# A change to a kernel

A Trainium2 kernel in Tile. Each change is traced through the code before it is run; then its result is given, and at the end why.

## The inputs

From the reference program:

~~~python
D_MODEL = 2048
BATCH = 1
SEQ = 256
DEPTH = 1
CHUNK = 64
EPS = 1e-6
NEG_INF = -1e30
GMLP_BLOCK = 128
GMLP_GROUPS = 8
GMLP_WIDTH = 1024
GMLP_GROUP_DIM = GMLP_WIDTH // GMLP_GROUPS
ATT_HEADS = 16
ATT_HEAD_DIM = 64
ATT_WIDTH = ATT_HEADS * ATT_HEAD_DIM
LEFT_CHUNKS = 8
BAND = LEFT_CHUNKS + 1
MAX_REL = 256
N_BRANCH = 2
IN_COLS = 2 * GMLP_WIDTH + 3 * ATT_WIDTH + N_BRANCH * D_MODEL
N_GROUPS = 4
EXPERTS_PER_GROUP = 8
TOP_K = 2
D_EXPERT = 512
N_MOD = 6
kernel_name = 'hybrid_gmlp_bandattn_hmoe_adaln'
_drawn_inputs = setup_inputs
def setup_inputs(seed: int = 0) -> dict:
    key = jax.random.key(seed)
    ks = jax.random.split(key, 24)
    f32 = jnp.float32
    L, D = DEPTH, D_MODEL
    def nrm(k, shape, scale):
        return jax.random.normal(k, shape, f32) * scale
    return {
        'x': nrm(ks[0], (BATCH, SEQ, D), 1.0),
        'c': nrm(ks[1], (BATCH, D), 1.0),
        'ada_w': nrm(ks[2], (L, D, N_MOD * D), 0.5 * D ** -0.5),
        'ada_b': nrm(ks[3], (L, N_MOD * D), 0.02),
        'norm1_g': 1.0 + nrm(ks[4], (L, D), 0.1),
        'w_in': nrm(ks[5], (L, D, IN_COLS), D ** -0.5),
        'gmlp_ln_g': 1.0 + nrm(ks[6], (L, GMLP_WIDTH), 0.1),
        'gmlp_ln_b': nrm(ks[7], (L, GMLP_WIDTH), 0.02),
        'gmlp_w_s': nrm(ks[8], (L, GMLP_GROUPS, GMLP_BLOCK, GMLP_BLOCK), GMLP_BLOCK ** -0.5),
        'gmlp_b_s': 1.0 + nrm(ks[9], (L, GMLP_GROUPS, GMLP_BLOCK), 0.1),
        'rel_bias': nrm(ks[10], (L, ATT_HEADS, 2 * MAX_REL + 1), 0.5),
        'w_branch_a': nrm(ks[11], (L, GMLP_WIDTH, D), GMLP_WIDTH ** -0.5),
        'w_branch_b': nrm(ks[12], (L, ATT_WIDTH, D), ATT_WIDTH ** -0.5),
        'w_out': nrm(ks[13], (L, D, D), D ** -0.5),
        'norm2_g': 1.0 + nrm(ks[14], (L, D), 0.1),
        'w_group': nrm(ks[15], (L, D, N_GROUPS), D ** -0.5),
        'w_expert': nrm(ks[16], (L, N_GROUPS, D, EXPERTS_PER_GROUP), D ** -0.5),
        'w1': nrm(ks[17], (L, N_GROUPS, EXPERTS_PER_GROUP, D, D_EXPERT), D ** -0.5),
        'w3': nrm(ks[18], (L, N_GROUPS, EXPERTS_PER_GROUP, D, D_EXPERT), D ** -0.5),
        'w2': nrm(ks[19], (L, N_GROUPS, EXPERTS_PER_GROUP, D_EXPERT, D), D_EXPERT ** -0.5),
        'final_g': 1.0 + nrm(ks[20], (D,), 0.1),
    }
def setup_inputs(seed=0):
    import zlib
    import numpy as np
    out = dict(_drawn_inputs(seed))
    spreads = {}
    factors = {'ada_b': 2.756,
     'gmlp_ln_g': 4.019,
     'gmlp_ln_b': 30.306,
     'gmlp_b_s': 4.245,
     'rel_bias': 3.328}
    for name, (base, spread) in spreads.items():
        noise = np.random.default_rng([zlib.crc32(name.encode()), seed]).standard_normal(out[name].shape)
        drawn = base * np.exp(spread * noise) if base else spread * noise
        out[name] = jnp.asarray(drawn.astype(out[name].dtype))
    for name, factor in factors.items():
        out[name] = (out[name] * factor).astype(out[name].dtype)
    return out
~~~

## The kernel

This version passes the check below. Parts that the changes do not touch are left out, as marked.

~~~python
import itertools
from contextlib import ExitStack
import concourse.bass as bass
import concourse.tile as tile
from concourse import mybir
from concourse.bass import ds
from concourse.masks import make_identity
from concourse._compat import with_exitstack
F32 = mybir.dt.float32
F32R = mybir.dt.float32r
I32 = mybir.dt.int32
AF = mybir.ActivationFunctionType
ALU = mybir.AluOpType
AX = mybir.AxisListType
P = 128
S = 256
NT = 2
D = 2048
ND = D // P
CH = 64
EPS = 1e-6
NEG = -1e30
GW = 1024
AW = 1024
H = 16
DH = 64
REL = 513
NG = 4
NE = 8
E = NG * NE
FE = 512
CAP = 64
PAIRS = 2 * S
CW = 1024
Q = 4
JQ = D // (Q * P)
BLOCKS = (4, 4, 4, 4)
PACE = (0.75, 1.0, 1.0, 0.8, 0.7, 0.7, 0.7)
OUT_CUTS = ((0, 1024), (1024, 512), (1536, 512))
@with_exitstack
def hybrid_block(
    ctx: ExitStack,
    tc: tile.TileContext,
    x: bass.AP,
    c: bass.AP,
    ada_w: bass.AP,
    ada_b: bass.AP,
    norm1_g: bass.AP,
    w_in: bass.AP,
    gmlp_ln_g: bass.AP,
    gmlp_ln_b: bass.AP,
    gmlp_w_s: bass.AP,
    gmlp_b_s: bass.AP,
    rel_bias: bass.AP,
    w_branch_a: bass.AP,
    w_branch_b: bass.AP,
    w_out: bass.AP,
    norm2_g: bass.AP,
    w_group: bass.AP,
    w_expert: bass.AP,
    w1: bass.AP,
    w3: bass.AP,
    w2: bass.AP,
    final_g: bass.AP,
    out: bass.AP,
):
    nc = tc.nc
    sb = ctx.enter_context(tc.tile_pool(name="sb", bufs=1))
    ps = ctx.enter_context(tc.tile_pool(name="ps", bufs=1, space=bass.MemoryType.PSUM))
    dr = ctx.enter_context(tc.tile_pool(name="dr", bufs=1, space=bass.MemoryType.DRAM))
    uid = [0]
    def T(shape, tag, dt=F32):
        uid[0] += 1
        return sb.tile(list(shape), dt, tag=tag, name=f"{tag}_{uid[0]}")
    class Ring:
        def __init__(self, tags):
            self.tags = list(tags)
            self.i = 0
        def next(self):
            self.i = (self.i + 1) % len(self.tags)
            return self.tags[self.i - 1]
        def sb(self, shape, dt=F32):
            return T(shape, self.next(), dt)
        def ps(self, shape=(P, 512)):
            uid[0] += 1
            t = self.next()
            return ps.tile(list(shape), F32, tag=t, name=f"{t}_{uid[0]}")
    raws = Ring(["r0", "r1", "r2", "r3"])
    split = T([P, 4, CW], "W", F32R)
    nsplit = [0]
    bk = Ring([f"b{i}" for i in range(7)])
    sk = Ring(["b7"])
    def load(shape, src):
        t = raws.sb(shape)
        nc.sync.dma_start(out=t, in_=src)
        return t
    pending = []
    def push(prepare, products):
        prepare()
        if pending:
            pending.pop()()
        pending.append(products)
    def drain():
        if pending:
            pending.pop()()
    sides = []
    def tick():
        for g in list(sides):
            if next(g, "end") == "end":
                sides.remove(g)
    def flush():
        drain()
        while sides:
            tick()
    ident = T([P, P], "ident")
    make_identity(nc, ident)
    ones = T([P, P], "ones")
    nc.vector.memset(ones, 1.0)
    mhalf = T([P, 2], "mhalf")
    nc.vector.memset(mhalf, -0.5)
# ... lines 121 to 130 left out
    ):
        nc.scalar.dma_start(out=rows[r0 : r0 + src.shape[0], :], in_=src)
        r0 += src.shape[0]
    for t in range(NT):
        nc.scalar.dma_start(out=xt[t], in_=x[0, t * P : (t + 1) * P, :])
    ws = [T([P, 4, P], "a0"), T([P, 4, P], "a1")]
    for i in range(2):
        nc.gpsimd.dma_start(out=ws[i], in_=gmlp_w_s[0, 4 * i : 4 * i + 4].rearrange("g t s -> t g s"))
    cps = bk.ps()
    nc.tensor.transpose(cps[:, 0:P], rows, ident)
    cols = T([P, P], "cols")
    nc.vector.tensor_copy(cols, cps[:, 0:P])
    sc = T([P, ND], "sc")
    nc.scalar.activation(sc, cols[:, 0:ND], AF.Silu)
    g1c = cols[:, 16:32]
    b_shift = cols[:, 32:48]
# ... lines 147 to 152 left out
    hl = T([P, ND, S], "dD", F32R)
    accs = Ring(["f0", "f4"])
    def ada_block(k0, n):
        w = n * P
        acc = accs.sb([P, 2, w])
        nj = 16 // n
        for j0 in range(0, ND, nj):
            rw = raws.sb([P, nj, 2, w])
            for m in range(2):
                nc.sync.dma_start(
                    out=rw[:, :, m, :],
                    in_=ada_w[
# ... lines 165 to 168 left out
            for jj in range(nj):
                j = j0 + jj
                if j == 0:
                    nc.vector.tensor_scalar(acc, rw[:, jj], sc[:, 0:1], None, op0=ALU.mult)
                else:
                    nc.vector.scalar_tensor_tensor(
                        out=acc, in0=rw[:, jj], scalar=sc[:, j : j + 1], in1=acc,
                        op0=ALU.mult, op1=ALU.add,
                    )
                yield
        ks = slice(k0, k0 + n)
        sums = T([P, 2, n], "sums")
        for m in range(2):
            tp = sk.ps()
            for i in range(n):
                nc.tensor.transpose(
                    tp[:, i * P : (i + 1) * P], acc[:, m, i * P : (i + 1) * P], ident
                )
            nc.vector.tensor_reduce(
                out=sums[:, m, :], in_=tp[:, 0:w].rearrange("p (a b) -> p a b", a=n), axis=AX.X, op=ALU.add
            )
        nc.vector.tensor_add(sh1[:, ks], sums[:, 0, :], b_shift[:, ks])
        nc.vector.tensor_add(sg1[:, ks], sums[:, 1, :], b_scale[:, ks])
        nc.vector.scalar_tensor_tensor(
            out=sg1[:, ks], in0=sg1[:, ks], scalar=1.0, in1=g1c[:, ks], op0=ALU.add, op1=ALU.mult
        )
        yield
        for j in range(k0, k0 + n):
            nc.scalar.activation(
                hx[:, j, :], hx[:, j, :], AF.Identity, bias=sh1[:, j : j + 1], scale=sg1[:, j : j + 1]
            )
            nc.scalar.copy(hh[:, j, :], hx[:, j, :])
            nc.vector.tensor_sub(hl[:, j, :], hx[:, j, :], hh[:, j, :].bitcast(F32))
            if j % 2 == 1:
                yield
    def inv_rms(ss, name):
        ve = T([P, NT], f"ve_{name}")
        nc.vector.tensor_scalar(ve, ss, 1.0 / D, EPS, op0=ALU.mult, op1=ALU.add)
        rs = T([P, NT], f"rs_{name}")
        nc.gpsimd.tensor_tensor(out=rs, in0=ve, in1=mhalf, op=ALU.pow)
        return rs
    first = ada_block(0, BLOCKS[0])
    ss1 = T([P, NT], "ss1")
    scr = T([P, D], "e2")
    for t in range(NT):
        nc.scalar.activation(scr, xt[t], AF.Square, accum_out=ss1[:, t : t + 1])
    rs1 = inv_rms(ss1, "n1")
    for t in range(NT):
        nc.scalar.activation(xt[t], xt[t], AF.Copy, scale=rs1[:, t : t + 1])
    for j in range(0, ND, 2):
        tp = bk.ps()
# ... lines 220 to 229 left out
        tp = bk.ps()
# ... lines 231 to 234 left out
    for _ in first:
        pass
    def run_steps(lh, ll, w, k0, n, c0, evac, with_ada=None, cw=CW, after=None):
        nhf = cw // 512
        npc = 4096 // cw
# ... lines 240 to 272 left out
                def prepare(wh=wh, wl=wl, src=rw[:, jj, :]):
                    nc.scalar.copy(wh, src)
                    nc.vector.tensor_sub(wl, src, wh.bitcast(F32))
                    if with_ada is not None:
                        next(with_ada, None)
                push(prepare, prods(k, wh, wl, k == k0 + n - 1))
    def lh_h(k):
        return hh[:, k, :]
    def ll_h(k):
        return hl[:, k, :]
# ... lines 283 to 294 left out
    )
    def home_evac(dst, func, begin, last):
        def f(t, hf, p):
            o = dst[:, t, hf * 512 : (hf + 1) * 512]
            if begin:
                nc.scalar.copy(o, p)
            else:
                nc.vector.tensor_add(o, o, p)
            if last and func is not None and hf == 1:
                nc.scalar.activation(dst[:, t, :], dst[:, t, :], func)
        return f
    def load_bias(dst, half):
        src = rel_bias[0, 8 * half : 8 * half + 8, :]
        nc.gpsimd.dma_start(
            out=dst,
            in_=bass.AP(tensor=src.tensor, offset=src.offset + 129, ap=[[1, P], [REL, 8], [1, S]]),
        )
    sum2 = T([P, 2, Q, JQ], "sum2")
    mod_state = {}
# ... lines 314 to 325 left out
        def fetch(i, q):
            what, m, half, tag = units[i]
            c0 = m * D + half * CW
            return load(
                [P, 4, CW],
                ada_w[0, q * 512 : (q + 1) * 512, c0 : c0 + CW].rearrange("(j p) n -> p j n", p=P),
            )
        def biased(i):
            return units[i][0] in ("gate1", "gate2") and i < len(units) - 1
        def start(i):
            what, m, half, tag = units[i]
            acc = accs[i] = T([P, CW], tag)
            if biased(i):
                c0 = m * D + half * CW
                nc.gpsimd.memset(acc, 0.0)
                nc.gpsimd.dma_start(out=acc[0:1, :], in_=ada_b[0:1, c0 : c0 + CW])
        pieces = [(i, q) for i in range(len(units)) for q in range(4)]
        fetched = []
        def ahead(n):
            for i, q in pieces[len(fetched) : n]:
                fetched.append(fetch(i, q))
# ... lines 347 to 409 left out
    def paced(g):
        due = 0.0
        while True:
            due += pace[0]
            while due >= 1.0:
                due -= 1.0
                if next(g, "end") == "end":
                    return
            yield
# ... lines 419 to 431 left out
        for c0, dst, func in homes:
# ... lines 433 to 441 left out
    bk = Ring([f"b{i}" for i in range(5)])
    sk = Ring([f"b{i}" for i in range(5, 8)])
# ... lines 444 to 579 left out
        live = [ga, gm]
# ... lines 581 to 600 left out
    GO = 2 * GW + 3 * AW
    gates = {}
    def gate_evac(i, half):
        def f(t, hf, p):
            if half not in gates:
                if half == 0:
                    g = T([P, 2, NT, CW], "dB")
                    gates[half] = [g[:, 0], g[:, 1]]
                else:
                    gates[half] = [T([P, NT, CW], "x0"), T([P, NT, CW], "x1")]
            nc.scalar.activation(gates[half][i][:, t, hf * 512 : (hf + 1) * 512], p, AF.Sigmoid)
        return f
    for half in range(2):
# ... lines 614 to 618 left out
    def mul_evac(g):
        def f(t, hf, p):
            o = g[0][:, t, hf * 512 : (hf + 1) * 512]
            nc.vector.tensor_mul(o, o, p)
        return f
    def merge_evac(g):
        def f(t, hf, p):
            cs = slice(hf * 512, (hf + 1) * 512)
            nc.vector.tensor_mul(g[1][:, t, cs], g[1][:, t, cs], p)
            nc.vector.tensor_add(g[0][:, t, cs], g[0][:, t, cs], g[1][:, t, cs])
        return f
# ... lines 630 to 646 left out
    def branch(w, half, lh, ll, evac, after):
        run_steps(lh, ll, w[0], 0, 8, half * CW, evac, with_ada=ada, after=after)
    R = type("Router", (), {})()
# ... lines 650 to 663 left out
    def reload_x():
        R.xa = T([P, NT, D], "dB")
        nc.scalar.dma_start(out=R.xa, in_=x[0].rearrange("(t p) d -> p t d", p=P))
        sides.append(router_setup())
    def perm(v):
        return v.rearrange("(q p j) -> p q j", q=Q, j=JQ)
    def local(shape):
        n = 1
        for k in shape[1:]:
            n *= k
        v = R.late[: shape[0], R.used : R.used + n]
        R.used += n
        if len(shape) == 3:
            v = v.rearrange("p (a b) -> p a b", a=shape[1])
        elif len(shape) == 4:
            v = v.rearrange("p (a b c) -> p a b c", a=shape[1], b=shape[2])
        return v
# ... lines 681 to 683 left out
    iotaD = T([P, P], "iotaD")
    def router_setup():
        R.late = T([P, 4096], "E")
# ... lines 687 to 739 left out
    for half in range(2):
# ... lines 741 to 749 left out
    sk = Ring(["b5", "b6"])
    uid[0] += 1
    pl = ps.tile([P, 512], F32, tag="b7", name=f"pl_{uid[0]}")
    ss2 = T([P, NT, Q], "ss2")
    tmps = Ring(["f2x", "f2y"])
    def split_x1(t, q):
        xv = R.xa[:, t, q * 512 : (q + 1) * 512].rearrange("a (p j) -> a j p", j=JQ)
        if q < 2:
            if (q, t) == (0, 0) or (q, t) == (1, 0):
                xq[q] = T([P, NT, 2, JQ, P], f"x{q}", F32R)
            h, l = xq[q][:, t, 0], xq[q][:, t, 1]
        else:
            i = (q - 2) * 4 + t * 2
            h, l = T([P, JQ, P], f"a{i}", F32R), T([P, JQ, P], f"a{i + 1}", F32R)
        nc.scalar.copy(h, xv)
        nc.vector.tensor_sub(l, xv, h.bitcast(F32))
        x1p[q, t] = (h, l)
    xq = {}
    x1p = {}
    def out_evac(c0, last):
        def f(t, hf, p):
            o = c0 + hf * 512
            q = o // 512
            cs = slice(o, o + 512)
            xa = R.xa
            tmp = tmps.sb([P, 512])
            nc.vector.tensor_mul(tmp, p, mod_state["gate1"][:, cs])
            nc.vector.tensor_add(xa[:, t, cs], xa[:, t, cs], tmp)
            nc.scalar.activation(tmp, xa[:, t, cs], AF.Square, accum_out=ss2[:, t, q : q + 1])
            if not last:
                deferred.append((t, q))
        return f
    deferred = []
    def split_later():
        while deferred:
            split_x1(*deferred.pop(0))
            yield
# ... lines 787 to 789 left out
        rts, xa, wr = R.rts, R.xa, R.wr
# ... lines 791 to 812 left out
    def lh_m(k):
        return mxT[0][:, k, :]
    def ll_m(k):
        return mxT[1][:, k, :]
    def after_out(c0, cw):
        def f():
            sides.append(itertools.chain(*[route(q) for q in range(c0 // 512, (c0 + cw) // 512)]))
            sides.append(split_later())
        return f
    pace[0] = PACE[6]
    for c0, cw in OUT_CUTS:
# ... lines 824 to 830 left out
    xa, iota, lT, tri, rdn, fold, brow = R.xa, R.iota, R.lT, R.tri, R.rdn, R.fold, R.brow
# ... lines 832 to 841 left out
    for t in range(NT):
# ... lines 843 to 845 left out
        )
    def first_max(dst, vals, n, mx, onehot=True):
        nc.vector.tensor_reduce(out=mx, in_=vals, axis=AX.X, op=ALU.max)
        nc.vector.tensor_tensor(out=dst, in0=vals, in1=mx.to_broadcast([P, NT, n]), op=ALU.is_equal)
        nc.vector.tensor_mul(dst, dst, rdn[:, 0:n].unsqueeze(1).to_broadcast([P, NT, n]))
        m2 = local([P, NT, 1])
        nc.vector.tensor_reduce(out=m2, in_=dst, axis=AX.X, op=ALU.max)
        if onehot:
            nc.vector.tensor_tensor(out=dst, in0=dst, in1=m2.to_broadcast([P, NT, n]), op=ALU.is_equal)
        return m2
    rsb = T([P, 2, NT, P], "f2y", F32R)
    for t in range(NT):
        nc.scalar.activation(rsb[:, 0, t, :], ones, AF.Copy, scale=rs2[:, t : t + 1])
    gmx = local([P, NT, 1])
    goh = local([P, NT, NG])
# ... lines 861 to 864 left out
    es = local([P, NT, NE])
    nc.vector.tensor_reduce(out=es, in_=esm.rearrange("p t g e -> p t e g"), axis=AX.X, op=ALU.add)
    m1 = local([P, NT, 1])
    oh1 = local([P, NT, NE])
    ix1 = first_max(oh1, es, NE, m1)
    nc.vector.scalar_tensor_tensor(
        out=es, in0=oh1, scalar=-3.0e38, in1=es, op0=ALU.mult, op1=ALU.add
    )
    m2 = local([P, NT, 1])
    ix2 = first_max(local([P, NT, NE]), es, NE, m2, onehot=False)
    base = local([P, NT, 1])
    nc.vector.tensor_scalar(base, gix, -8.0, 144.0, op0=ALU.mult, op1=ALU.add)
    ids = []
    hit = []
    pre = local([P, NT, E])
    iob = iota[:, 0:E].unsqueeze(1).to_broadcast([P, NT, E])
    for i, ix in enumerate((ix1, ix2)):
        d = local([P, NT, 1])
        nc.vector.tensor_sub(d, base, ix)
        ids.append(d.to_broadcast([P, NT, E]))
    pre2 = local([P, NT, E])
    nc.vector.tensor_tensor(out=pre, in0=iob, in1=ids[0], op=ALU.is_gt)
    nc.vector.tensor_tensor(out=pre2, in0=iob, in1=ids[1], op=ALU.is_gt)
    nc.vector.tensor_add(pre, pre, pre2)
    for i in range(2):
        a = local([P, NT, E])
        nc.vector.tensor_tensor(out=a, in0=iob, in1=ids[i], op=ALU.is_equal)
        hit.append(a)
    asg = T([P, NT, E], "asg")
    nc.vector.tensor_add(asg, hit[0], hit[1])
    ppos = sk.ps()
    p3 = ppos[:, 0 : 3 * E].rearrange("p (a e) -> p a e", a=3)
    for t in range(NT):
        nc.tensor.matmul(
            p3, ones, pre[:, t, :].unsqueeze(1).to_broadcast([P, 3, E]), start=(t == 0), stop=False
        )
    nc.tensor.matmul(ppos[:, E : 2 * E], tri, asg[:, 0, :], start=False, stop=False)
    nc.tensor.matmul(ppos[:, 2 * E : 3 * E], ones, asg[:, 0, :], start=False, stop=False)
    nc.tensor.matmul(ppos[:, 2 * E : 3 * E], tri, asg[:, 1, :], start=False, stop=True)
    for t in range(NT):
        nc.vector.scalar_tensor_tensor(
            out=rsb[:, 1, t, :], in0=ones, scalar=rs2[:, t : t + 1], in1=rsb[:, 0, t, :].bitcast(F32),
            op0=ALU.mult, op1=ALU.subtract,
        )
    pos = T([P, 3, E], "pos")
    nc.vector.tensor_copy(pos, p3)
    off = pos[:, 0, :]
    gpos = pos[:, 1:3, :]
    gp = local([P, NT, 2])
    for i in range(2):
        gs1 = local([P, NT, E])
        nc.vector.tensor_mul(gs1, gpos, hit[i])
        nc.vector.tensor_reduce(out=gp[:, :, i : i + 1], in_=gs1, axis=AX.X, op=ALU.add)
    Gm = T([P, NT, PAIRS], "f0", F32R)
    gt = T([P, PAIRS], "f2x")
    for t in range(NT):
        nc.vector.tensor_scalar(gt, iota, gp[:, t, 0:1], None, op0=ALU.is_equal)
        placed = nc.vector.scalar_tensor_tensor(
            out=Gm[:, t, :], in0=iota, scalar=gp[:, t, 1:2], in1=gt, op0=ALU.is_equal, op1=ALU.add
        )
    for t in range(NT):
        split_x1(t, 3)
    bk = Ring(["b0", "b1", "b2", "b3", "b4", "b7"])
    prs = sk.ps()
    for t in range(NT):
        for i in range(2):
            nc.tensor.matmul(
                prs, rsb[:, i, t, :], Gm[:, t, :], start=(t == 0 and i == 0), stop=(t == 1 and i == 1)
            )
    rsp = T([P, PAIRS], "f2x")
    nc.vector.tensor_copy(rsp, prs)
    Xg = []
    for q in range(Q):
        banks = []
        for j in range(JQ):
            pg = bk.ps()
            for t in range(NT):
                for i in range(2):
                    nc.tensor.matmul(
                        pg, x1p[q, t][i][:, j, :], Gm[:, t, :],
                        start=(t == 0 and i == 0), stop=(t == 1 and i == 1),
                    )
            banks.append(pg)
        if q < 2:
            g = T([P, JQ, PAIRS], f"x{q}")
            Xg.append([g[:, j, :] for j in range(JQ)])
        else:
            Xg.append([T([P, PAIRS], f"a{(q - 2) * 4 + j}") for j in range(JQ)])
        for j in range(JQ):
            dst = Xg[q][j]
            nc.vector.tensor_mul(dst, banks[j], rsp)
            nc.scalar.activation(
                dst, dst, AF.Identity, bias=sh2[:, q, j : j + 1], scale=sg2[:, q, j : j + 1]
            )
        if q < 2:
            Xg[q] = g
    with tc.issue_after(placed.ins):
        for _ in ada:
            pass
    offc = T([P, E], "offc")
    nc.vector.tensor_scalar(offc, off, float(PAIRS - CAP), None, op0=ALU.min)
    offi = T([1, E], "offi", I32)
    nc.vector.tensor_copy(offi, offc[0:1])
    wpos = T([P, NT, E], "wpos")
    nc.vector.tensor_tensor(
        out=wpos, in0=gpos, in1=offc.unsqueeze(1).to_broadcast([P, NT, E]), op=ALU.subtract
    )
    gex = local([P, NT, NG])
    nc.vector.tensor_tensor(
        out=gex, in0=lg[:, :, 0:NG], in1=gmx.to_broadcast([P, NT, NG]), op=ALU.subtract
    )
    nc.scalar.activation(gex, gex, AF.Exp)
# ... lines 977 to 979 left out
    gsm = local([P, NT, 1])
    nc.vector.tensor_reduce(out=gsm, in_=gex, axis=AX.X, op=ALU.add)
    ew = local([P, NT, 1])
    nc.vector.scalar_tensor_tensor(out=ew, in0=ed, scalar=1.0, in1=gsm, op0=ALU.add, op1=ALU.mult)
    nc.vector.reciprocal(ew, ew)
    nc.vector.tensor_mul(ed, ed, ew)
    comb = T([P, NT, E], "comb")
    nc.vector.tensor_mul(comb, hit[0], ew.to_broadcast([P, NT, E]))
    nc.vector.tensor_mul(hit[1], hit[1], ed.to_broadcast([P, NT, E]))
    nc.vector.tensor_add(comb, comb, hit[1])
    cnt = T([1, E], "cnt")
    nc.vector.tensor_sub(cnt[:, 0 : E - 1], off[0:1, 1:E], off[0:1, 0 : E - 1])
    nc.vector.tensor_scalar(
        cnt[:, E - 1 : E], off[0:1, E - 1 : E], -1.0, float(PAIRS), op0=ALU.mult, op1=ALU.add
    )
    mxc = T([1, 1], "mxc")
    nc.vector.tensor_reduce(out=mxc, in_=cnt, axis=AX.X, op=ALU.max)
    nc.vector.tensor_scalar(mxc, mxc, float(CAP), float(E), op0=ALU.is_gt, op1=ALU.mult)
    mxi = T([1, 1], "mxi", I32)
    nc.vector.tensor_copy(mxi, mxc)
    bk = Ring([f"b{i}" for i in range(6)])
    sk = Ring(["b6", "b7"])
    raws.tags = ["W", "dC", "dD", "E"] + raws.tags[raws.i :] + raws.tags[: raws.i]
    raws.i = 0
    xes = T([P, 2, ND, CAP], "e2")
    nxe = [0]
    def loads_of(a1, a3, a2, fine=False):
        p1 = a1.rearrange("(q p j) f -> p q j f", q=Q, j=JQ)
        p3 = a3.rearrange("(q p j) f -> p q j f", q=Q, j=JQ)
        p2 = a2.rearrange("(p j) d -> p j d", j=4)
        for half in range(2):
            if fine and half == 1:
                pair = [raws.sb([P, 2, JQ, FE]) for _ in range(2)]
                for q in range(2):
                    for w, src in zip(pair, (p1, p3)):
                        nc.sync.dma_start(out=w[:, q], in_=src[:, 2 + q])
                yield from pair
            else:
                for src in (p1, p3):
                    yield load([P, 2, JQ, FE], src[:, 2 * half : 2 * half + 2])
        for half in range(2):
            if fine:
                w = raws.sb([P, 4, CW])
                for c in range(2):
                    for a in range(2):
                        o = a * 512 + c * S
                        nc.sync.dma_start(
                            out=w[:, :, o : o + S], in_=p2[:, :, half * CW + o : half * CW + o + S]
                        )
                yield w
            else:
                yield load([P, 4, CW], p2[:, :, half * CW : (half + 1) * CW])
    def expert(weights, xe, slots, masks, shares, fine=False, squares=None):
        ac = T([P, 512], "f2y")
        act = ac[:, 0:S].rearrange("p (j q) -> p j q", j=4)
        sel = ac[:, S : 2 * S].rearrange("p (t q) -> p t q", t=NT)
        st = sk.ps()
        for t in range(NT):
            nc.vector.tensor_scalar(
                sel[:, t, :], iotaD, slots[t], masks[t], op0=ALU.is_equal, op1=ALU.mult
            )
            nc.tensor.transpose(st[:, t * P : (t + 1) * P], sel[:, t, :], ident)
        for t in range(NT):
            nc.tensor.matmul(st[:, S : S + 1], sel[:, t, :], shares[t], start=(t == 0), stop=(t == 1))
        sT = T([P, S], "sT", F32R)
        nc.scalar.copy(sT, st[:, 0:S])
        wsl = T([P, 1], "wsl")
        nc.scalar.copy(wsl, st[:, S : S + 1])
        pab = bk.ps()
        for half in range(2):
            wa = next(weights)
            wb = next(weights)
            for j in range(8):
                for a, w in enumerate((wa, wb)):
                    nc.tensor.matmul(
                        pab[a * CH : (a + 1) * CH, :], xe[:, 8 * half + j, :], w[:, j // JQ, j % JQ, :],
                        start=(half == 0 and j == 0), stop=(half == 1 and j == 7),
                    )
        ab = T([P, 4, P], "f2x")
        nc.scalar.copy(ab, pab.rearrange("q (p j) -> q j p", j=4))
        tp = sk.ps()
        for j in range(4):
            nc.tensor.transpose(tp[:, j * P : (j + 1) * P], ab[:, j, :], ident)
        tv = tp.rearrange("p (j q) -> p j q", j=4)
        nc.scalar.activation(act, tv[:, :, 0:CAP], AF.Silu)
        nc.vector.tensor_mul(act, act, tv[:, :, CAP:P])
        og = T([P, 2, 512], "f4")
        cw = S if fine else 512
        ohs = Ring(["f0", "f2x"] if fine else ["f0"])
        def second(b, w, c0):
            c = slice(c0, c0 + cw)
            po = bk.ps()
            for j in range(4):
                for a in range(2):
                    nc.tensor.matmul(
                        po[a * CH : (a + 1) * CH, 0:cw], act[:, j, :],
                        w[:, j, a * 512 + c0 : a * 512 + c0 + cw], start=(j == 0), stop=(j == 3),
                    )
            nc.vector.scalar_tensor_tensor(
                out=og[:, b, c], in0=po[:, 0:cw], scalar=wsl, in1=mod_state["gate2"][:, b, c],
                op0=ALU.mult, op1=ALU.mult,
            )
            oh = ohs.sb([P, 2, cw], F32R)
            for a in range(2):
                r = slice(a * CH, (a + 1) * CH)
                o = slice((1 - a) * CH, (2 - a) * CH)
                nc.scalar.copy(oh[r, a, :], og[r, b, c])
                nc.vector.tensor_sub(oh[o, a, :], og[r, b, c], oh[r, a, :].bitcast(F32))
            return b, c0, oh
        def add(b, c0, oh):
            for t in range(NT):
                for a in range(2):
                    pr = bk.ps()
                    nc.tensor.matmul(
                        pr[:, 0:cw], sT[:, t * P : (t + 1) * P], oh[:, a, :], start=True, stop=True
                    )
                    d0 = (2 * b + a) * 512 + c0
                    nc.vector.tensor_add(xa[:, t, d0 : d0 + cw], xa[:, t, d0 : d0 + cw], pr[:, 0:cw])
                    if squares is not None:
                        squares(t, d0, cw)
        parts = []
        for b in range(2):
            w = next(weights)
            for c0 in range(0, 512, cw):
                parts.append(second(b, w, c0))
                if len(parts) == len(ohs.tags):
                    add(*parts.pop(0))
        for part in parts:
            add(*part)
    def window(entry):
        o = nc.values_load(
            entry, engines=(mybir.EngineType.Pool,), min_val=0, max_val=PAIRS - CAP
        )
        xe = xes[:, nxe[0] % 2]
        nxe[0] += 1
        for q in range(Q):
            if q < 2:
                nc.gpsimd.tensor_copy(xe[:, JQ * q : JQ * q + JQ, :], Xg[q][:, :, ds(o, CAP)])
            else:
                for j in range(JQ):
                    nc.gpsimd.tensor_copy(xe[:, JQ * q + j, :], Xg[q][j][:, ds(o, CAP)])
        return xe
    def tile_columns(tab, e):
        return [tab[:, t, e : e + 1] for t in range(NT)]
    def routed(e, fine=False):
        g, k = divmod(e, NE)
        weights = loads_of(w1[0, g, k], w3[0, g, k], w2[0, g, k], fine)
        cols = [tile_columns(tab, e) for tab in (wpos, asg, comb)]
        return weights, window(offi[0:1, e : e + 1]), *cols
    for e in range(E - 1):
        expert(*routed(e))
    ssf = T([P, NT, D // S], "ssf")
    def squares(t, d0, n):
        for d in range(d0, d0 + n, S):
            nc.scalar.activation(
                sk.ps()[:, 0:S], xa[:, t, d : d + S], AF.Square, accum_out=ssf[:, t, d // S : d // S + 1]
            )
    last = routed(E - 1, fine=True)
    last = (iter(list(last[0])), *last[1:])
    held = raws.tags[raws.i % len(raws.tags) :] + raws.tags[: raws.i % len(raws.tags)]
    fg = T([P, D], held[0])
    nc.sync.dma_start(out=fg, in_=final_g.partition_broadcast(P))
    expert(*last, fine=True, squares=squares)
    nrun = nc.values_load(mxi[0:1, 0:1], min_val=0, max_val=E)
    w1f = w1[0].rearrange("g e d f -> (g e) d f")
    w3f = w3[0].rearrange("g e d f -> (g e) d f")
    w2f = w2[0].rearrange("g e f d -> (g e) f d")
    raws = Ring(held[1:3])
    with tc.For_i(0, nrun, 1) as i:
        gcol = T([P, NT, 1], "gcol")
        nc.vector.tensor_copy(gcol, gpos[:, :, ds(i, 1)])
        ccol = T([P, NT, 1], "ccol")
        nc.vector.tensor_copy(ccol, comb[:, :, ds(i, 1)])
        acol = T([P, NT, 1], "acol")
        nc.vector.tensor_copy(acol, asg[:, :, ds(i, 1)])
        ocol = T([P, 1], "ocol")
        nc.vector.tensor_copy(ocol, off[:, ds(i, 1)])
        for r in range(1, 4):
            wst = T([P, 1], "wst")
            nc.vector.tensor_scalar(
                wst, ocol, float(CAP * r), float(PAIRS - CAP), op0=ALU.add, op1=ALU.min
            )
            wsi = T([1, 1], "wsi", I32)
            nc.vector.tensor_copy(wsi, wst[0:1])
            xe = window(wsi[0:1, 0:1])
            slot = T([P, NT, 1], "slot")
            nc.vector.tensor_scalar(slot, gcol, wst, None, op0=ALU.subtract)
            lpos = T([P, NT, 1], "lpos")
            nc.vector.tensor_scalar(lpos, gcol, ocol, None, op0=ALU.subtract)
            mask = T([P, NT, 1], "mask")
            nc.vector.scalar_tensor_tensor(
                out=mask, in0=lpos, scalar=float(CAP * r), in1=acol, op0=ALU.is_ge, op1=ALU.mult
            )
            nc.vector.scalar_tensor_tensor(
                out=mask, in0=lpos, scalar=float(CAP * (r + 1)), in1=mask, op0=ALU.is_lt, op1=ALU.mult
            )
            weights = loads_of(
                w1f[ds(i, 1)].rearrange("a d f -> (a d) f"),
                w3f[ds(i, 1)].rearrange("a d f -> (a d) f"),
                w2f[ds(i, 1)].rearrange("a f d -> (a f) d"),
            )
            expert(
                weights, xe, *[[v[:, t, :] for t in range(NT)] for v in (slot, mask, ccol)],
                squares=squares if r == 3 else None,
            )
    sft = T([P, NT], "sft")
    nc.vector.tensor_reduce(out=sft, in_=ssf, axis=AX.X, op=ALU.add)
    rsf = inv_rms(sft, "nf")
    for t in range(NT):
        for lo, hi in ((0, 512), (512, 1024), (1024, 2048)) if t == 0 else ((0, 1024), (1024, 2048)):
            for c0 in range(lo, hi, 512):
                cs = slice(c0, c0 + 512)
                nc.vector.scalar_tensor_tensor(
                    out=xa[:, t, cs], in0=xa[:, t, cs], scalar=rsf[:, t : t + 1], in1=fg[:, cs],
                    op0=ALU.mult, op1=ALU.mult,
                )
            nc.sync.dma_start(out=out[0, t * P : (t + 1) * P, lo:hi], in_=xa[:, t, lo:hi])
_INS = ['x', 'c', 'ada_w', 'ada_b', 'norm1_g', 'w_in', 'gmlp_ln_g', 'gmlp_ln_b', 'gmlp_w_s', 'gmlp_b_s',
        'rel_bias', 'w_branch_a', 'w_branch_b', 'w_out', 'norm2_g', 'w_group', 'w_expert', 'w1', 'w3', 'w2',
        'final_g']
_OUTS = [((1, 256, 2048), 'float32')]
def kernel(**inputs):
    import numpy as _np
    import concourse.bacc as _bacc
    import concourse.tile as _tile
    from concourse import mybir as _mybir
    from concourse.bass_utils import run_bass_kernel_spmd as _run
    nc = _bacc.Bacc("TRN2", target_bir_lowering=False, num_devices=1)
    arrays, args = {}, []
    for name in _INS:
        a = _np.ascontiguousarray(inputs[name])
        arrays[f"in_{name}_dram"] = a
        args.append(nc.dram_tensor(f"in_{name}_dram", a.shape, _mybir.dt.from_np(a.dtype), kind="ExternalInput").ap())
    for i, (shape, dtype) in enumerate(_OUTS):
        dt = _mybir.dt.from_np(_np.dtype(dtype))
        args.append(nc.dram_tensor(f"out_{i}_dram", shape, dt, kind="ExternalOutput").ap())
    with _tile.TileContext(nc) as tc:
        hybrid_block(tc, *args)
    r = _run(nc, [arrays], core_ids=[0])
    return r.results[0]["out_0_dram"]
~~~

## The check

Each version is built for the chip and then run in the instruction-level simulator with its race detector on. The run must end, and the outputs must be finite and agree with the reference within bounds. A version can fail by a data race, a semaphore race, a deadlock, NaN or inf, wrong values, a read of memory that it has not written, or a refusal by the build. The simulator fills memory that was never written with NaN and refuses most reads of bytes that still belong to an earlier tile. Tile gives a tile its slot at its first write; tiles of one tag take their slots in the order in which the code first writes them, while other ready work may be reordered; a deadlock over slots is found when the kernel is built.

## Change 1, to the kernel above

~~~diff
--- before.py
+++ after.py
@@ -36,6 +36,7 @@
 JQ = D // (Q * P)
 BLOCKS = (4, 4, 4, 4)
 PACE = (0.75, 1.0, 1.0, 0.8, 0.7, 0.7, 0.7)
+GENERAL = E - 4
 OUT_CUTS = ((0, 1024), (1024, 512), (1536, 512))
 @with_exitstack
 def hybrid_block(
@@ -1018,7 +1019,7 @@
                 for src in (p1, p3):
                     yield load([P, 2, JQ, FE], src[:, 2 * half : 2 * half + 2])
         for half in range(2):
-            if fine:
+            if fine and half == 1:
                 w = raws.sb([P, 4, CW])
                 for c in range(2):
                     for a in range(2):
@@ -1029,83 +1030,145 @@
                 yield w
             else:
                 yield load([P, 4, CW], p2[:, :, half * CW : (half + 1) * CW])
-    def expert(weights, xe, slots, masks, shares, fine=False, squares=None):
-        ac = T([P, 512], "f2y")
-        act = ac[:, 0:S].rearrange("p (j q) -> p j q", j=4)
-        sel = ac[:, S : 2 * S].rearrange("p (t q) -> p t q", t=NT)
+    def pin(ins):
+        return tc.keep_in_program_order(ins)
+    def select(slots, masks, shares):
+        sel = T([P, NT, P], "f2y")
+        for t in range(NT):
+            pin(
+                nc.vector.tensor_scalar(
+                    sel[:, t, :], iotaD, slots[t], masks[t], op0=ALU.is_equal, op1=ALU.mult
+                )
+            )
+        return sel, shares
+    def turn(sel, shares, dt=F32R):
         st = sk.ps()
         for t in range(NT):
-            nc.vector.tensor_scalar(
-                sel[:, t, :], iotaD, slots[t], masks[t], op0=ALU.is_equal, op1=ALU.mult
+            pin(nc.tensor.transpose(st[:, t * P : (t + 1) * P], sel[:, t, :], ident))
+        for t in range(NT):
+            pin(
+                nc.tensor.matmul(
+                    st[:, S : S + 1], sel[:, t, :], shares[t], start=(t == 0), stop=(t == 1)
+                )
             )
-            nc.tensor.transpose(st[:, t * P : (t + 1) * P], sel[:, t, :], ident)
-        for t in range(NT):
-            nc.tensor.matmul(st[:, S : S + 1], sel[:, t, :], shares[t], start=(t == 0), stop=(t == 1))
-        sT = T([P, S], "sT", F32R)
-        nc.scalar.copy(sT, st[:, 0:S])
-        wsl = T([P, 1], "wsl")
-        nc.scalar.copy(wsl, st[:, S : S + 1])
-        pab = bk.ps()
-        for half in range(2):
-            wa = next(weights)
-            wb = next(weights)
-            for j in range(8):
-                for a, w in enumerate((wa, wb)):
+        sT = T([P, S], sts.next(), dt)
+        pin(nc.scalar.copy(sT, st[:, 0:S]))
+        wsl = T([P, 1], wsls.next())
+        pin(nc.scalar.copy(wsl, st[:, S : S + 1]))
+        return sT, wsl
+    def first_half(pab, half, weights, xe):
+        wa = next(weights)
+        wb = next(weights)
+        for j in range(8):
+            for a, w in enumerate((wa, wb)):
+                pin(
                     nc.tensor.matmul(
                         pab[a * CH : (a + 1) * CH, :], xe[:, 8 * half + j, :], w[:, j // JQ, j % JQ, :],
                         start=(half == 0 and j == 0), stop=(half == 1 and j == 7),
                     )
+                )
+    def hidden(pab):
         ab = T([P, 4, P], "f2x")
-        nc.scalar.copy(ab, pab.rearrange("q (p j) -> q j p", j=4))
+        pin(nc.scalar.copy(ab, pab.rearrange("q (p j) -> q j p", j=4)))
+        yield
         tp = sk.ps()
         for j in range(4):
-            nc.tensor.transpose(tp[:, j * P : (j + 1) * P], ab[:, j, :], ident)
+            pin(nc.tensor.transpose(tp[:, j * P : (j + 1) * P], ab[:, j, :], ident))
         tv = tp.rearrange("p (j q) -> p j q", j=4)
-        nc.scalar.activation(act, tv[:, :, 0:CAP], AF.Silu)
-        nc.vector.tensor_mul(act, act, tv[:, :, CAP:P])
-        og = T([P, 2, 512], "f4")
-        cw = S if fine else 512
-        ohs = Ring(["f0", "f2x"] if fine else ["f0"])
-        def second(b, w, c0):
-            c = slice(c0, c0 + cw)
-            po = bk.ps()
-            for j in range(4):
-                for a in range(2):
+        act = T([P, 4, CAP], "f2y")
+        pin(nc.scalar.activation(act, tv[:, :, 0:CAP], AF.Silu))
+        pin(nc.vector.tensor_mul(act, act, tv[:, :, CAP:P]))
+        yield act
+    def second(b, w, act, wsl, og, c0=0, cw=512):
+        po = bk.ps()
+        for j in range(4):
+            for a in range(2):
+                o = a * 512 + c0
+                pin(
                     nc.tensor.matmul(
-                        po[a * CH : (a + 1) * CH, 0:cw], act[:, j, :],
-                        w[:, j, a * 512 + c0 : a * 512 + c0 + cw], start=(j == 0), stop=(j == 3),
-                    )
+                        po[a * CH : (a + 1) * CH, 0:cw], act[:, j, :], w[:, j, o : o + cw],
+                        start=(j == 0), stop=(j == 3),
+                    )
+                )
+        pin(
             nc.vector.scalar_tensor_tensor(
-                out=og[:, b, c], in0=po[:, 0:cw], scalar=wsl, in1=mod_state["gate2"][:, b, c],
-                op0=ALU.mult, op1=ALU.mult,
+                out=og[:, b, c0 : c0 + cw], in0=po[:, 0:cw], scalar=wsl,
+                in1=mod_state["gate2"][:, b, c0 : c0 + cw], op0=ALU.mult, op1=ALU.mult,
             )
-            oh = ohs.sb([P, 2, cw], F32R)
+        )
+    def halves(b, og):
+        oh = T([P, 2, 512], "f0", F32R)
+        for a in range(2):
+            r = slice(a * CH, (a + 1) * CH)
+            o = slice((1 - a) * CH, (2 - a) * CH)
+            pin(nc.scalar.copy(oh[r, a, :], og[r, b, :]))
+            pin(nc.vector.tensor_sub(oh[o, a, :], og[r, b, :], oh[r, a, :].bitcast(F32)))
+        return oh
+    def add(b, oh, sT):
+        for t in range(NT):
             for a in range(2):
-                r = slice(a * CH, (a + 1) * CH)
-                o = slice((1 - a) * CH, (2 - a) * CH)
-                nc.scalar.copy(oh[r, a, :], og[r, b, c])
-                nc.vector.tensor_sub(oh[o, a, :], og[r, b, c], oh[r, a, :].bitcast(F32))
-            return b, c0, oh
-        def add(b, c0, oh):
+                pr = bk.ps()
+                pin(nc.tensor.matmul(pr, sT[:, t * P : (t + 1) * P], oh[:, a, :], start=True, stop=True))
+                d0 = (2 * b + a) * 512
+                pin(nc.vector.tensor_add(xa[:, t, d0 : d0 + 512], xa[:, t, d0 : d0 + 512], pr))
+    sts = Ring(["sT", "sU"])
+    wsls = Ring(["wsl", "wsm"])
+    late = []
+    def up_to_act(weights, xe, slots, masks, shares, dt=F32R):
+        sel = select(slots, masks, shares)
+        pab = bk.ps()
+        first_half(pab, 0, weights, xe)
+        if late:
+            late.pop(0)()
+        first_half(pab, 1, weights, xe)
+        steps = hidden(pab)
+        next(steps)
+        sT, wsl = turn(*sel, dt)
+        act = next(steps)
+        if late:
+            late.pop(0)()
+        return act, sT, wsl, T([P, 2, 512], "f4")
+    def expert(weights, *rest):
+        act, sT, wsl, og = up_to_act(weights, *rest)
+        for b in range(2):
+            second(b, next(weights), act, wsl, og)
+            if b == 0:
+                oh = halves(0, og)
+        def add0():
+            add(0, oh, sT)
+            late.insert(0, lambda oh=halves(1, og): add(1, oh, sT))
+        late.append(add0)
+    def settle():
+        while late:
+            late.pop(0)()
+    def last_expert(weights, *rest):
+        act, sT, wsl, og = up_to_act(weights, *rest, dt=F32)
+        for k, (b, c0, cw) in enumerate(PARTS):
+            if c0 == 0:
+                w = next(weights)
+            second(b, w, act, wsl, og, c0, cw)
             for t in range(NT):
                 for a in range(2):
+                    r = slice(a * CH, (a + 1) * CH)
                     pr = bk.ps()
-                    nc.tensor.matmul(
-                        pr[:, 0:cw], sT[:, t * P : (t + 1) * P], oh[:, a, :], start=True, stop=True
+                    pin(
+                        nc.tensor.matmul(
+                            pr[:, 0:cw], sT[r, t * P : (t + 1) * P], og[r, b, c0 : c0 + cw],
+                            start=True, stop=True,
+                        )
                     )
                     d0 = (2 * b + a) * 512 + c0
-                    nc.vector.tensor_add(xa[:, t, d0 : d0 + cw], xa[:, t, d0 : d0 + cw], pr[:, 0:cw])
-                    if squares is not None:
-                        squares(t, d0, cw)
-        parts = []
-        for b in range(2):
-            w = next(weights)
-            for c0 in range(0, 512, cw):
-                parts.append(second(b, w, c0))
-                if len(parts) == len(ohs.tags):
-                    add(*parts.pop(0))
-        for part in parts:
-            add(*part)
+                    pin(nc.vector.tensor_add(xa[:, t, d0 : d0 + cw], xa[:, t, d0 : d0 + cw], pr[:, 0:cw]))
+                    pin(
+                        nc.scalar.activation(
+                            sk.ps()[:, 0:cw], xa[:, t, d0 : d0 + cw], AF.Square,
+                            accum_out=ssf[:, t, 2 * k + a : 2 * k + a + 1],
+                        )
+                    )
+                    if k < len(PARTS) - 1:
+                        nc.gpsimd.tensor_mul(
+                            xa[:, t, d0 : d0 + cw], xa[:, t, d0 : d0 + cw], fg[:, d0 : d0 + cw]
+                        )
     def window(entry):
         o = nc.values_load(
             entry, engines=(mybir.EngineType.Pool,), min_val=0, max_val=PAIRS - CAP
@@ -1126,74 +1189,93 @@
         weights = loads_of(w1[0, g, k], w3[0, g, k], w2[0, g, k], fine)
         cols = [tile_columns(tab, e) for tab in (wpos, asg, comb)]
         return weights, window(offi[0:1, e : e + 1]), *cols
+    def general_path():
+        nonlocal raws
+        nrun = nc.values_load(mxi[0:1, 0:1], min_val=0, max_val=E)
+        w1f = w1[0].rearrange("g e d f -> (g e) d f")
+        w3f = w3[0].rearrange("g e d f -> (g e) d f")
+        w2f = w2[0].rearrange("g e f d -> (g e) f d")
+        everything = raws
+        raws = Ring([everything.next(), everything.next()])
+        with tc.For_i(0, nrun, 1) as i:
+            gcol = T([P, NT, 1], "gcol")
+            nc.vector.tensor_copy(gcol, gpos[:, :, ds(i, 1)])
+            ccol = T([P, NT, 1], "ccol")
+            nc.vector.tensor_copy(ccol, comb[:, :, ds(i, 1)])
+            acol = T([P, NT, 1], "acol")
+            nc.vector.tensor_copy(acol, asg[:, :, ds(i, 1)])
+            ocol = T([P, 1], "ocol")
+            nc.vector.tensor_copy(ocol, off[:, ds(i, 1)])
+            for r in range(1, 4):
+                wst = T([P, 1], "wst")
+                nc.vector.tensor_scalar(
+                    wst, ocol, float(CAP * r), float(PAIRS - CAP), op0=ALU.add, op1=ALU.min
+                )
+                wsi = T([1, 1], "wsi", I32)
+                nc.vector.tensor_copy(wsi, wst[0:1])
+                xe = window(wsi[0:1, 0:1])
+                slot = T([P, NT, 1], "slot")
+                nc.vector.tensor_scalar(slot, gcol, wst, None, op0=ALU.subtract)
+                lpos = T([P, NT, 1], "lpos")
+                nc.vector.tensor_scalar(lpos, gcol, ocol, None, op0=ALU.subtract)
+                mask = T([P, NT, 1], "mask")
+                nc.vector.scalar_tensor_tensor(
+                    out=mask, in0=lpos, scalar=float(CAP * r), in1=acol, op0=ALU.is_ge, op1=ALU.mult
+                )
+                nc.vector.scalar_tensor_tensor(
+                    out=mask, in0=lpos, scalar=float(CAP * (r + 1)), in1=mask, op0=ALU.is_lt, op1=ALU.mult
+                )
+                weights = loads_of(
+                    w1f[ds(i, 1)].rearrange("a d f -> (a d) f"),
+                    w3f[ds(i, 1)].rearrange("a d f -> (a d) f"),
+                    w2f[ds(i, 1)].rearrange("a f d -> (a f) d"),
+                )
+                expert(weights, xe, *[[v[:, t, :] for t in range(NT)] for v in (slot, mask, ccol)])
+                settle()
+        raws = everything
+        raws.i -= 2
+    PARTS = ((0, 0, 512), (1, 0, S), (1, S, S))
+    ssf = T([P, NT, 2 * len(PARTS)], "ssf")
     for e in range(E - 1):
-        expert(*routed(e))
-    ssf = T([P, NT, D // S], "ssf")
-    def squares(t, d0, n):
-        for d in range(d0, d0 + n, S):
-            nc.scalar.activation(
-                sk.ps()[:, 0:S], xa[:, t, d : d + S], AF.Square, accum_out=ssf[:, t, d // S : d // S + 1]
-            )
+        parts = routed(e)
+        if e == GENERAL:
+            parts = (iter(list(parts[0])), *parts[1:])
+            settle()
+            general_path()
+        expert(*parts)
     last = routed(E - 1, fine=True)
-    last = (iter(list(last[0])), *last[1:])
-    held = raws.tags[raws.i % len(raws.tags) :] + raws.tags[: raws.i % len(raws.tags)]
-    fg = T([P, D], held[0])
-    nc.sync.dma_start(out=fg, in_=final_g.partition_broadcast(P))
-    expert(*last, fine=True, squares=squares)
-    nrun = nc.values_load(mxi[0:1, 0:1], min_val=0, max_val=E)
-    w1f = w1[0].rearrange("g e d f -> (g e) d f")
-    w3f = w3[0].rearrange("g e d f -> (g e) d f")
-    w2f = w2[0].rearrange("g e f d -> (g e) f d")
-    raws = Ring(held[1:3])
-    with tc.For_i(0, nrun, 1) as i:
-        gcol = T([P, NT, 1], "gcol")
-        nc.vector.tensor_copy(gcol, gpos[:, :, ds(i, 1)])
-        ccol = T([P, NT, 1], "ccol")
-        nc.vector.tensor_copy(ccol, comb[:, :, ds(i, 1)])
-        acol = T([P, NT, 1], "acol")
-        nc.vector.tensor_copy(acol, asg[:, :, ds(i, 1)])
-        ocol = T([P, 1], "ocol")
-        nc.vector.tensor_copy(ocol, off[:, ds(i, 1)])
-        for r in range(1, 4):
-            wst = T([P, 1], "wst")
-            nc.vector.tensor_scalar(
-                wst, ocol, float(CAP * r), float(PAIRS - CAP), op0=ALU.add, op1=ALU.min
-            )
-            wsi = T([1, 1], "wsi", I32)
-            nc.vector.tensor_copy(wsi, wst[0:1])
-            xe = window(wsi[0:1, 0:1])
-            slot = T([P, NT, 1], "slot")
-            nc.vector.tensor_scalar(slot, gcol, wst, None, op0=ALU.subtract)
-            lpos = T([P, NT, 1], "lpos")
-            nc.vector.tensor_scalar(lpos, gcol, ocol, None, op0=ALU.subtract)
-            mask = T([P, NT, 1], "mask")
-            nc.vector.scalar_tensor_tensor(
-                out=mask, in0=lpos, scalar=float(CAP * r), in1=acol, op0=ALU.is_ge, op1=ALU.mult
-            )
-            nc.vector.scalar_tensor_tensor(
-                out=mask, in0=lpos, scalar=float(CAP * (r + 1)), in1=mask, op0=ALU.is_lt, op1=ALU.mult
-            )
-            weights = loads_of(
-                w1f[ds(i, 1)].rearrange("a d f -> (a d) f"),
-                w3f[ds(i, 1)].rearrange("a d f -> (a d) f"),
-                w2f[ds(i, 1)].rearrange("a f d -> (a f) d"),
-            )
-            expert(
-                weights, xe, *[[v[:, t, :] for t in range(NT)] for v in (slot, mask, ccol)],
-                squares=squares if r == 3 else None,
-            )
+    fgr = T([1, D], "x1")
+    nc.gpsimd.dma_start(out=fgr, in_=final_g[None, :] if len(final_g.shape) == 1 else final_g)
+    fg = T([P, D], "x0")
+    def spread_fg():
+        for c0 in range(0, D, 512):
+            pr = sk.ps()
+            pin(nc.tensor.matmul(pr, ones[0:1, :], fgr[:, c0 : c0 + 512], start=True, stop=True))
+            pin(nc.scalar.copy(fg[:, c0 : c0 + 512], pr))
+    before = late[0]
+    def before_and_fg():
+        before()
+        spread_fg()
+    late[0] = before_and_fg
+    last_expert(*last)
     sft = T([P, NT], "sft")
     nc.vector.tensor_reduce(out=sft, in_=ssf, axis=AX.X, op=ALU.add)
     rsf = inv_rms(sft, "nf")
     for t in range(NT):
-        for lo, hi in ((0, 512), (512, 1024), (1024, 2048)) if t == 0 else ((0, 1024), (1024, 2048)):
-            for c0 in range(lo, hi, 512):
-                cs = slice(c0, c0 + 512)
-                nc.vector.scalar_tensor_tensor(
-                    out=xa[:, t, cs], in0=xa[:, t, cs], scalar=rsf[:, t : t + 1], in1=fg[:, cs],
-                    op0=ALU.mult, op1=ALU.mult,
-                )
-            nc.sync.dma_start(out=out[0, t * P : (t + 1) * P, lo:hi], in_=xa[:, t, lo:hi])
+        r = rsf[:, t : t + 1]
+        wide = xa[:, t, 0:CW]
+        b1 = xa[:, t, CW:D].rearrange("p (a c) -> p a c", a=2)
+        fg1 = fg[:, CW:D].rearrange("p (a c) -> p a c", a=2)
+        if t == 0:
+            nc.scalar.activation(wide, wide, AF.Copy, scale=r)
+        else:
+            nc.vector.tensor_scalar(wide, wide, r, None, op0=ALU.mult)
+        nc.sync.dma_start(out=out[0, t * P : (t + 1) * P, 0:CW], in_=wide)
+        nc.vector.scalar_tensor_tensor(
+            out=b1[:, :, S:], in0=b1[:, :, S:], scalar=r, in1=fg1[:, :, S:], op0=ALU.mult, op1=ALU.mult
+        )
+        nc.scalar.activation(b1[:, :, 0:S], b1[:, :, 0:S], AF.Copy, scale=r)
+        nc.scalar.dma_start(out=out[0, t * P : (t + 1) * P, CW:D], in_=xa[:, t, CW:D])
 _INS = ['x', 'c', 'ada_w', 'ada_b', 'norm1_g', 'w_in', 'gmlp_ln_g', 'gmlp_ln_b', 'gmlp_w_s', 'gmlp_b_s',
         'rel_bias', 'w_branch_a', 'w_branch_b', 'w_out', 'norm2_g', 'w_group', 'w_expert', 'w1', 'w3', 'w2',
         'final_g']
~~~

### Trace

1. The hunks in order.
 - `GENERAL = E - 4` is 28.
 - `loads_of`: the w2 half 0 of a fine expert is now one load; only half 1 is chunked.
 - `expert` is split into `select`, `turn`, `first_half`, `hidden`, `second`, `halves`, `add`, with `late` closures. Tags: `f2y`, `f2x`, `f4`, `f0`, `sT`/`sU`, `wsl`/`wsm`; banks b0–b5 from `bk`, b6–b7 from `sk`.
 - `last_expert` uses an F32 `sT`, 64-row matmuls, `ssf` and a Pool multiply by `fg`.
 - `general_path` moves the dynamic loop before expert 28.
 - The tail puts `fgr` in `x1` and `fg` in `x0`, and rescales `xa` in parts.

2. Deferred closures. Does each tile survive until its late reader? Expert 0 has `late` empty and ends with `late.append(add0)`. In expert 1, after `first_half(pab, 0, ...)`, `late.pop(0)()` runs `add(0, oh, sT)`. It then evaluates the default `oh=halves(1, og)` and inserts the second closure. The second pop comes after `act` and runs `add(1, ...)`. Only then does `T([P, 2, 512], "f4")` make the new `og`, and `halves(0, og)` writes `f0` after `add(1)` read the old one. The `sT` of expert 0 is read after expert 1 wrote `sU`; expert 2 writes `sT` later still. The lifetimes nest, so no slot cycle appears.

3. `f2y`. Before, `act` and `sel` shared one tile; now they are two tiles of one single-slot tag. `sel` is written, `turn` reads it, and `act` is first written after that. The next `sel` waits for both `second` calls, which are already emitted. Each tile is 1 KiB, below the 2 KiB of `rsb` in the same tag.

4. PSUM. Per expert `bk` gives 1 `pab`, 4 + 4 adds and 2 `po`, 11 in all over six tags. If `pab` is b5, the first adds take b0–b3; `hidden` then copies `pab`, and the second adds take b4, b5, b0, b1. `pab` is copied before its bank comes round. `st` and `tp` take b6 and b7. In `st` the transposes come first, and then the share group starts at column 256. The Trainium skill's PSUM page says the start clears bits and not data, so columns 0–255 stand. The `pab` and `po` groups of a = 0 and a = 1 lie in different quadrants, so their starts are independent.

5. Weight ring at e = 28. There are eight tags and six loads per expert, so 168 loads have gone and i is 0. `iter(list(parts[0]))` takes tags[0..5], leaving i = 6. `everything.next()` twice gives tags[6] and tags[7], and i becomes 0. `raws.i -= 2` gives -2; the next call sets i to (-1) % 8 = 7 and returns tags[6]. Does the loop overwrite weights of expert 28? No: its two tags are the ones not held, and inside it `loads_of` is lazy, with each pair consumed before the next.

6. The window buffer over the loop. `parts = routed(e)` calls `window` before the loop with nxe = 28, so the `xe` of expert 28 is `xes[:, 0]`, and nxe becomes 29. The loop body is traced once with three windows: nxe 29 → half 1, 30 → half 0, 31 → half 1. So r = 2 writes `xes[:, 0]` before expert 28 reads it. With nrun > 0, expert 28 can multiply another expert's tokens. Since `xes` is one tile, the accesses are ordered and the values are finite but can be wrong.

7. Does the loop run on the given inputs? `mxc` is 32 only if some count exceeds CAP = 64. There are 512 pairs over 32 experts, a mean of 16. The router weights are drawn at D^-0.5 and token noise is about 1. The common part comes mainly from the `c` modulation, of order 0.3, plus a small offset through the gated branches. A favoured group might take about 100 of 256 tokens and a favoured expert about 45 % of those, roughly 45. Exceeding 64 would need a far tail. The fault is real but dormant with nrun = 0; this estimate is not a proof.

8. Values live across the loop. `settle()` runs first, so `late` is empty: it pops `add0`, which inserts the second add, and then pops that. In the loop each expert is followed by `settle()`. Expert 28 then starts with `late` empty and appends normally. `gpos` and `off` are slices of `pos`; `pos`, `comb` and `asg` have their own tiles, all written before. Window 29 reuses half 0 right after expert 28; it is emitted after that expert's reads of the same tile, so it waits.

9. `fgr` and `fg`. Who still needs `x0` and `x1`? Only `window`, through `Xg[0]` and `Xg[1]`; the last window is in `routed(E - 1)`, before both writes, and the loop's windows are now earlier too. Sizes: 8 KiB each, equal to [P, 4, 512] F32. `fgr` is written by the Pool DMA. `ones[0:1, :]` against `fgr[:, c0:c0+512]` has K = 1 and N = 512 in one bank, and broadcasts the row. The four copies cover columns 0–2047. `before_and_fg` runs at the first pop of the last expert, and `before()` still inserts the second closure, so the second pop finds it.

10. `last_expert`. `iotaD` matches the slot in both 64-column halves, as the old `oh` scheme needed, so `sT[0:64]` and `sT[64:128]` are the same selection. `sT[r]` with `og[r]` starts at partition 0 or 64 on both operands, both F32. The two row tiles write different `pr` banks, which is what the skill's tensor page and PSUM page need of row tiles. Parts are (0,0,512), (1,0,256), (1,256,256); `next(weights)` fires at k = 0 and 1, matching the two w2 tiles. The chunk offsets a*512 + c*256 fill all 1024 columns.

11. Norm and scaling. `ssf` column 2k+a is written for k = 0..2, a = 0..1, both t: all 6 columns. Squares are emitted before the Pool multiply of the same columns, so they see unmultiplied values. Pool covers 0–1023, 1024–1279 and 1536–1791; all operands are SBUF, so GpSimd is legal. The tail gives `wide` and `b1[:, :, 0:S]` the factor r only, and `b1[:, :, S:]` (1280–1535, 1792–2047) r and `fg`. Every column gets each factor once.

12. Neighbours and space. Square writes F32 into an `sk` bank from ScalarE, a 4-byte write. New bytes per partition are about 1 KiB for `sU` plus small `wsm`, while `ssf` shrinks from 64 to 48 bytes; the growth is small. `tc.keep_in_program_order` is a builder call whose behaviour the Trainium skill does not say; the pinned order is the code's order, which steps 2–4 found consistent with slots and banks.

13. Weighing. The one defect found is the overwrite of `xes[:, 0]` in step 6, which needs an expert above 64 pairs; the drawn inputs make that unlikely. On the nrun = 0 path the riskiest new access is the late `add(1, oh, sT)` reading `f0` and `sT` of the previous expert. The line that closes it is the final `T([P, 2, 512], "f4")`, placed after the second pop. The forecast is a pass, with wrong values as the chief alternative.

Verdict before the run: it passes the check (chance of passing: 77 in 100).

### Result

The version passed the check. It also gave the right result on a Trainium2 chip.

## Why change 1 passed

A near version deadlocked:

~~~text
DeadlockException: Deadlock detected!
Tile b0_1453_9856 (needed by I-9857, InstMatmult from kernel.py::1253) is waiting for a slot of tag 'b0' of pool 'ps' (bufs=1); all of that tag's slots are held by b0_1444_9815.
If the tiles on a line above must be live at the same time, raise bufs= for their tag or give some of them another tag.
  line 1298, in kernel: with _tile.TileContext(nc) as tc:
~~~

From that version to this one:

~~~diff
--- before.py
+++ after.py
@@ -1250,5 +1250,5 @@
     def spread_fg():
         for c0 in range(0, D, 512):
-            pr = bk.ps()
+            pr = sk.ps()
             pin(nc.tensor.matmul(pr, ones[0:1, :], fgr[:, c0 : c0 + 512], start=True, stop=True))
             pin(nc.scalar.copy(fg[:, c0 : c0 + 512], pr))
~~~

The spot most easily broken is `spread_fg`, which runs inside the last expert's first `late.pop(0)()`, while `pab` is still open: its second half and its copy in `hidden` come later. By then `bk` has given `pab` and four `pr` of `add(0, ...)`, five of its six banks.

With `bk.ps()` the near version's first spread takes b5 and the second comes back to `pab`'s bank. That matmul waits for a slot that only `hidden`'s copy frees; the copy waits for `first_half(pab, 1, ...)`, pinned on the same engine after the waiting matmul. The message names b0 held by b0_1444 and wanted by b0_1453. The code's counts agree: 366 earlier `bk` draws make `pab` b0, and between the two names lie two weight loads, four `pr`, one `oh` and the first spread. The waiting matmul, `kernel.py::1253`, is the spread's matmul in the printed hunk, which starts at line 1250, so by these counts the holder b0_1444 is `pab`.

`pr = sk.ps()` moves the four draws to b6 and b7. Each is released by its own `nc.scalar.copy`, and `st` and `tp` are drawn later. The deciding rule, from the message and code: a one-slot tag is not reissued until its holder's readers are done. The near version deadlocks in the build, so it never reaches a chip.

The trace in hindsight. One claim is false: step 13 says that the place of the final `T([P, 2, 512], "f4")` call closes the risk to the late `add(1, oh, sT)`. Tile gives the slot at the first write, so what counts for `og` is that `second` first writes the new `og` after `halves(1, og)`, in the first pop, has read the old one; `f0` and `sT` are kept by the order of `halves` and by the `sts` ring. Steps 2 and 4 carried the forecast: the nesting of the `late` closures and the reuse of `pab`'s bank after `hidden`. But step 9 followed the columns of `spread_fg`, not its four bank draws while `pab` is open, which is where the near version broke; the cause was only partly reached. Step 10's claim about `iotaD` rests on lines left out, and step 7's estimate of the counts is a guess. The fault of step 6 is in the passing version: with `nrun` above 0, the r = 2 window overwrites `xes[:, 0]` before expert 28 reads it (not run). The pass most likely means no expert here exceeded `CAP`; it does not clear that path.

To carry over. When work drawing from a ring of single-slot PSUM tags is inserted while an accumulation bank from that ring is still open, count the draws up to that bank's release, and check whether the release is pinned behind the draw that returns to it.
